# A change to a kernel

A Trainium2 kernel in Tile for eight cores. Each change is traced through the code before it is run; then its result is given, and at the end why.

## The inputs

From the reference program:

~~~python
D_MODEL = 1024
BATCH = 1
SEQ = 1024
DEPTH = 1
LRU_WIDTH = 5 * D_MODEL // 4
LRU_BLOCKS = 16
LRU_BLOCK = LRU_WIDTH // LRU_BLOCKS
CONV_WIDTH = 4
LRU_C = 8.0
RW_HEAD = 64
RW_WIDTH = D_MODEL
RW_HEADS = RW_WIDTH // RW_HEAD
RW_DECAY_LORA = 64
RW_AAA_LORA = 64
RW_MV_LORA = 32
RW_GATE_LORA = 160
RW_LN_EPS = 64e-5
ATT_HEAD = 64
ATT_HEADS = D_MODEL // ATT_HEAD
ATT_KV_HEADS = ATT_HEADS // 4
ATT_GROUP = ATT_HEADS // ATT_KV_HEADS
ATT_WIDTH = ATT_HEADS * ATT_HEAD
KV_WIDTH = ATT_KV_HEADS * ATT_HEAD
WINDOW = 128
BLOCK = 128
D_FF = -(-8 * D_MODEL // (3 * 256)) * 256
N_BRANCH = 3
RMS_EPS = 1e-6
QK_EPS = 1e-6
NEG_INF = -1e30
RW_SIZES = (RW_WIDTH, RW_WIDTH, RW_WIDTH, RW_DECAY_LORA, RW_AAA_LORA, RW_GATE_LORA)
RW_COLS = sum(RW_SIZES)
RW_POINTS = tuple(int(v) for v in np.cumsum(RW_SIZES)[:-1])
IN_SIZES = (LRU_WIDTH, LRU_WIDTH, RW_COLS, ATT_WIDTH, KV_WIDTH, KV_WIDTH, N_BRANCH * D_MODEL)
IN_COLS = sum(IN_SIZES)
~~~

The reference program's inputs, by name, type and shape, before any split over the cores:

~~~text
x: bfloat16 [1, 1024, 1024]
c: bfloat16 [1, 1024]
w_ada: bfloat16 [1, 1024, 6144]
b_ada: bfloat16 [1, 6144]
w_in: bfloat16 [1, 1024, 10528]
conv_w: bfloat16 [1, 4, 1280]
conv_b: bfloat16 [1, 1280]
lru_wa: bfloat16 [1, 16, 80, 80]
lru_ba: bfloat16 [1, 1280]
lru_wx: bfloat16 [1, 16, 80, 80]
lru_bx: bfloat16 [1, 1280]
lru_lambda: bfloat16 [1, 1280]
w_lru_o: bfloat16 [1, 1280, 1024]
rw_mu: bfloat16 [1, 3360]
rw_w0: bfloat16 [1, 1024]
rw_w2: bfloat16 [1, 64, 1024]
rw_a0: bfloat16 [1, 1024]
rw_a2: bfloat16 [1, 64, 1024]
rw_g2: bfloat16 [1, 160, 1024]
rw_kk: bfloat16 [1, 1024]
rw_ka: bfloat16 [1, 1024]
rw_rk: bfloat16 [1, 1024]
rw_ln_w: bfloat16 [1, 1024]
rw_ln_b: bfloat16 [1, 1024]
rw_v0: bfloat16 [0, 1024]
rw_v1: bfloat16 [0, 1024, 32]
rw_v2: bfloat16 [0, 32, 1024]
w_rw_o: bfloat16 [1, 1024, 1024]
q_gain: bfloat16 [1, 64]
k_gain: bfloat16 [1, 64]
sinks: bfloat16 [1, 16]
w_att_o: bfloat16 [1, 1024, 1024]
w_out: bfloat16 [1, 1024, 1024]
w_ffn_in: bfloat16 [1, 1024, 5632]
w_ffn_out: bfloat16 [1, 2816, 1024]
~~~

## The kernel

This version passes the check below.

~~~python
import math
import ml_dtypes
import numpy as np
import concourse.bass as bass
from concourse import mybir
from concourse.kernels.custom_comms.mesh import (
    tile_mesh_allgather_device,
    tile_mesh_alltoall_device,
)
BF = mybir.dt.bfloat16
F = mybir.dt.float32
A = mybir.AluOpType
AF = mybir.ActivationFunctionType
AX = mybir.AxisListType
GROUPS = [list(range(8))]
E8 = ("core_a", "core_b", "hbm")
def input_shard_spec():
    v = (None, E8)
    return {
        "c": (None, E8),
        "w_ada": (None, E8, None),
        "conv_w": (None, None, E8),
        "conv_b": v, "lru_ba": v, "lru_bx": v, "lru_lambda": v,
        "lru_wa": (None, E8, None, None),
        "lru_wx": (None, E8, None, None),
        "rw_w0": v, "rw_a0": v, "rw_kk": v, "rw_ka": v, "rw_rk": v, "rw_ln_w": v, "rw_ln_b": v,
        "rw_w2": (None, None, E8), "rw_a2": (None, None, E8), "rw_g2": (None, None, E8),
        "sinks": (None, E8),
    }
def _consts():
    p = np.arange(128)
    q = p % 64
    t = np.arange(64)
    cols = {}
    cols["ident"] = np.eye(128)
    cols["m1"] = np.concatenate([(q[:, None] < t[None]), (q[:, None] <= t[None])], 1)
    cols["mlow"] = q[:, None] > t[None]
    cols["idc"] = q[:, None] == t[None]
    for n in (1, 2, 4, 8, 16, 32):
        same = (q[:, None] // (2 * n)) == (t[None] // (2 * n))
        low = same & ((q[:, None] // n) % 2 == 1) & ((t[None] // n) % 2 == 0)
        up = same & ((t[None] // n) % 2 == 1) & ((q[:, None] // n) % 2 == 0)
        cols["lo%d" % n] = low
        cols["up%d" % n] = up
    bo = (p[:, None] // 64) == (p[None] // 64)
    cols["bones"] = bo
    cols["cen"] = np.eye(128) - bo / 64.0
    cols["hones"] = (p[:, None] // 64) == np.arange(2)[None]
    cols["hmean"] = ((p[:, None] // 64) == np.arange(2)[None]) / 64.0
    cols["dup"] = q[:, None] == q[None]
    kj = np.arange(256)
    ok = (kj[None] <= p[:, None] + 128) & (kj[None] > p[:, None])
    cols["amask"] = np.where(ok, 0.0, -1e30)
    off, arr, o = {}, [], 0
    for k, a in cols.items():
        a = np.asarray(a, dtype=np.float32)
        off[k] = (o, a.shape[1])
        arr.append(a)
        o += a.shape[1]
    if o % 2:
        arr.append(np.zeros((128, 1), np.float32))
    return off, np.concatenate(arr, 1).astype(ml_dtypes.bfloat16)
def kernel(tc, ins, outs):
    nc = tc.nc
    V, S, G, T = nc.vector, nc.scalar, nc.gpsimd, nc.tensor
    mm = lambda o, l, r, st=True, sp=True: T.matmul(o, lhsT=l, rhs=r, start=st, stop=sp, skip_group_check=True)
    pid = nc.partition_id()
    off, carr = _consts()
    cd = nc.inline_tensor(carr, name="kconsts")
    from contextlib import ExitStack
    with ExitStack() as es:
        cp = es.enter_context(tc.sbuf_pool(name="cp", bufs=1))
        mp = es.enter_context(tc.sbuf_pool(name="mp", bufs=1))
        pp = es.enter_context(tc.psum_pool(name="pp", bufs=1))
        early = ExitStack()
        wk = early.enter_context(tc.sbuf_pool(name="wk", bufs=1))
        cnt = [0]
        def nm(s):
            cnt[0] += 1
            return "%s_%d" % (s, cnt[0])
        def C(shape, dt=BF, n="c"):
            x = nm(n)
            return cp.tile(shape, dt, name=x, tag=x)
        def at(kb, shape, n="w"):
            return mp.tile(shape, BF, name=nm(n), offset=int(kb * 1024))
        def W(n="t", p=128):
            return wk.tile([p, 512], BF, name=nm(n), tag="b1", bufs=17)
        def W4(n="f", p=128):
            return wk.tile([p, 512], F, name=nm(n), tag="f2", bufs=2)
        def K2(shape, dt=BF, n="k2"):
            return wk.tile(shape, dt, name=nm(n), tag="k2", bufs=9)
        def K4(shape, dt=BF, n="k4"):
            return wk.tile(shape, dt, name=nm(n), tag="k4", bufs=4)
        def PA(shape=(128, 512), dt=F):
            return pp.tile(list(shape), dt, name=nm("pa"), tag="pa", bufs=3)
        def PR(shape=(128, 512), dt=F):
            return pp.tile(list(shape), dt, name=nm("pr"), tag="pr", bufs=4)
        def PY(shape=(128, 512), dt=F):
            return pp.tile(list(shape), dt, name=nm("py"), tag="py", bufs=1)
        def act(o, i, f, scale=1.0, bias=0.0, **kw):
            S.activation(out=o, in_=i, func=f, scale=scale, bias=bias, **kw)
        def tt(o, a, b, op=A.mult, e=None):
            (e or V).tensor_tensor(out=o, in0=a, in1=b, op=op)
        def ts(o, a, s1, s2=None, op0=A.mult, op1=None, e=None):
            if s2 is None:
                (e or V).tensor_scalar(out=o, in0=a, scalar1=s1, scalar2=None, op0=op0)
            else:
                (e or V).tensor_scalar(out=o, in0=a, scalar1=s1, scalar2=s2, op0=op0, op1=op1)
        def stt(o, a, s, b, op0, op1):
            V.scalar_tensor_tensor(out=o, in0=a, scalar=s, in1=b, op0=op0, op1=op1)
        def after(inst, prev, sync=False):
            dc = mybir.DependencyClass
            tc.add_manual_dep(inst.ins, prev.ins.name, mybir.DependencyInfo(dc.Sync if sync else dc.NoSync, mybir.DependencyReason.DATA), reason="order")
        cur = [None]
        def scope(name):
            if cur[0] is not None:
                cur[0].__exit__(None, None, None)
            cur[0] = nc.named_scope(name) if name else None
            if name:
                cur[0].__enter__()
        scope("loads")
        sd = nc.sync.dma_start
        cact = C([128, 1], BF, "cin")
        sd(out=cact[:], in_=ins["c"][:, :].rearrange("o p -> p o"))
        wa1 = at(32.5, [128, 2048])
        nc.scalar.dma_start(out=wa1[:], in_=ins["w_ada"][0, :, 0:2048])
        identt = C([128, 128], BF, "ident")
        sd(out=identt[:], in_=cd[:, off["ident"][0]:off["ident"][0] + 128])
        ident = identt[:]
        xs = [at(16.5 + 4 * i, [128, 2, 1024], "x") for i in range(4)]
        def xload(i, e):
            e.dma_start(out=xs[i][:], in_=ins["x"][0, i * 256:i * 256 + 256, :].rearrange("(a p) d -> p a d", p=128))
        xload(0, nc.sync)
        xload(1, nc.scalar)
        PV = C([19, 128], BF, "pv")
        V.memset(PV[:], 0.0)
        mu = ins["rw_mu"]
        PB = C([48, 128], BF, "pb")
        sd(out=PB[:], in_=ins["b_ada"][0].rearrange("(j p) -> j p", p=128))
        sd(out=PV[0:3, :], in_=mu[0, 0:3072].rearrange("(a r c) -> a r c", a=3, r=8)[:, bass.ds(pid, 1), :].rearrange("a r c -> a (r c)"))
        sd(out=PV[10:12, :], in_=mu[0, 3072:3328].rearrange("(a c) -> a c", a=2))
        sd(out=PV[12:13, 0:32], in_=mu[:, 3328:3360])
        xload(2, nc.sync)
        for q, k in enumerate(["rw_w0", "rw_a0", "rw_kk", "rw_ka", "rw_rk", "rw_ln_w", "rw_ln_b"]):
            sd(out=PV[3 + q:4 + q, :], in_=ins[k][:, :])
        xload(3, nc.sync)
        for q, k in ((13, "q_gain"), (14, "k_gain")):
            for j in range(2):
                sd(out=PV[q:q + 1, 64 * j:64 * j + 64], in_=ins[k][:, :])
        win = ins["w_in"][0]
        def wload(kb, pieces, width, eng):
            w = at(kb, [128, 8, width], "win")
            o = 0
            for start, n in pieces:
                eng.dma_start(out=w[:, :, o:o + n], in_=win[:, bass.ds(start, n)].rearrange("(k p) c -> p k c", p=128))
                o += n
            return w
        w_rkv = wload(41, [(2560 + 1024 * j + pid * 128, 128) for j in (1, 0, 2)], 384, nc.sync)
        w_lora = wload(36.5, [(5632, 288)], 288, nc.sync)
        consts = C([128, carr.shape[1] - 128], BF, "consts")
        sd(out=consts[:], in_=cd[:, 128:carr.shape[1]])
        K = lambda k: consts[:, off[k][0] - 128:off[k][0] - 128 + off[k][1]]
        idc = K("idc")
        w2a2 = C([128, 128], BF, "w2a2")
        sd(out=w2a2[0:64, :], in_=ins["rw_w2"][0])
        sd(out=w2a2[64:128, :], in_=ins["rw_a2"][0])
        g2w = C([128, 2, 128], BF, "g2w")
        sd(out=g2w[:, 0, :], in_=ins["rw_g2"][0, 0:128, :])
        sd(out=g2w[0:32, 1, :], in_=ins["rw_g2"][0, 128:160, :])
        w_lru = wload(16.5, [(pid * 160, 160), (1280 + pid * 160, 160)], 320, nc.sync)
        PL = C([16, 80], BF, "pl")
        sd(out=PL[0:8, :], in_=ins["conv_w"][0].rearrange("j (b c) -> (j b) c", b=2))
        for q, k in enumerate(["conv_b", "lru_ba", "lru_bx", "lru_lambda"]):
            sd(out=PL[8 + 2 * q:10 + 2 * q, :], in_=ins[k][0].rearrange("(b c) -> b c", b=2))
        lwa = C([80, 2, 80], BF, "lwa")
        lwx = C([80, 2, 80], BF, "lwx")
        sd(out=lwa[:], in_=ins["lru_wa"][0].rearrange("b i j -> i b j"))
        sd(out=lwx[:], in_=ins["lru_wx"][0].rearrange("b i j -> i b j"))
        snk = C([128, 2], BF, "snk")
        sd(out=snk[:], in_=ins["sinks"][:, :].to_broadcast([128, 2]))
        pid2 = pid // 2
        w_qkv = wload(21.5, [(5920 + pid * 128, 128), (6944 + pid2 * 64, 64), (7200 + pid2 * 64, 64)], 256, nc.sync)
        w_gate = wload(25.5, [(7456 + 1024 * j + pid * 128, 128) for j in range(3)], 384, nc.sync)
        wa2 = at(32.5, [128, 4096])
        sd(out=wa2[:], in_=ins["w_ada"][0, :, 2048:6144])
        mhalf = C([128, 16], F, "mhalf")
        V.memset(mhalf[:], -0.5)
        scope("mod")
        cs = C([128, 1], BF, "cs")
        cth = C([128, 1], F, "cth")
        act(cth[:], cact[:], AF.Tanh, scale=0.5)
        ts(cth[:], cth[:], 0.5, 0.5, A.mult, A.add)
        tt(cs[:], cth[:], cact[:])
        mod = C([128, 48], F, "mod")
        badaT = C([128, 48], F, "badaT")
        def bada(prev):
            pt = PR([128, 48], BF)
            after(T.transpose(pt[:], PB[:], ident[0:48, 0:48]), prev)
            V.tensor_copy(out=badaT[:], in_=pt[:])
        def modpart(w, j0, n):
            pm = PA([128, n])
            for j in range(n):
                last = mm(pm[:, j:j + 1], w[:, 128 * j:128 * j + 128], cs[:])
            mp = C([128, n], F, "mp")
            V.tensor_copy(out=mp[:], in_=pm[:])
            if j0 == 0:
                bada(last)
            mg = C([128, 8, n], F, "mg")
            tile_mesh_allgather_device(tc, mg[:], mp[:], "R p f -> S p R f", replica_groups=GROUPS)
            V.tensor_reduce(out=mod[:, j0:j0 + n], in_=mg[:].rearrange("p r f -> p f r"), axis=AX.X, op=A.add)
            tt(mod[:, j0:j0 + n], mod[:, j0:j0 + n], badaT[:, j0:j0 + n], A.add)
        modpart(wa1, 0, 16)
        ts(mod[:, 8:16], mod[:, 8:16], 1.0, op0=A.add)
        scope("xT")
        hT = mp.tile([128, 8, 1032], BF, name="hT", offset=0)
        G.memset(hT[:, :, 0:8], 0.0)
        ssq = C([128, 8], F, "ssq")
        rst = C([128, 8], F, "rst")
        def xstat(t):
            for u in (t, t + 1):
                junk = K2([128, 1024])
                act(junk[:], xs[u // 2][:, u % 2, :], AF.Square, accum_out=ssq[:, u:u + 1])
            ts(rst[:, t:t + 2], ssq[:, t:t + 2], 1.0 / 1024, 1e-6, A.mult, A.add)
            tt(rst[:, t:t + 2], rst[:, t:t + 2], mhalf[:, 0:2], A.pow, e=G)
        def xtile(t):
            xn = K2([128, 1024])
            ts(xn[:], xs[t // 2][:, t % 2, :], rst[:, t:t + 1])
            pt = (PA if t % 2 else PR)([128, 8, 128], BF)
            for k in range(8):
                T.transpose(pt[:, k, :], xn[:, 128 * k:128 * k + 128], ident)
            o = hT[:, :, 8 + 128 * t:136 + 128 * t]
            if t % 4 == 3:
                S.copy(out=o, in_=pt[:])
            else:
                V.tensor_copy(out=o, in_=pt[:])
        def affine(n):
            for k in range(8):
                o = hT[:, k, 8 + 512 * n:520 + 512 * n]
                if k == 3:
                    act(o, o, AF.Identity, scale=mod[:, 8 + k:9 + k], bias=mod[:, k:k + 1])
                else:
                    ts(o, o, mod[:, 8 + k:9 + k], mod[:, k:k + 1], A.mult, A.add, e=G if k in (1, 5) else V)
        for t in range(0, 8, 2):
            xstat(t)
        for t in range(4):
            xtile(t)
        affine(0)
        for t in range(4, 8):
            xtile(t)
        affine(1)
        scope("vecs")
        PVT = C([128, 19], F, "pvt")
        pt = PA([128, 19], BF)
        T.transpose(pt[:, 0:18], PV[0:18, :], ident[0:18, 0:18])
        V.tensor_copy(out=PVT[:, 0:18], in_=pt[:, 0:18])
        col = lambda j: PVT[:, j:j + 1]
        OMU = C([128, 13], F, "omu")
        ts(OMU[:], PVT[:, 0:13], -1.0, 1.0, A.mult, A.add)
        HV = C([128, 8], F, "hv")
        ts(HV[:, 0:2], PVT[:, 3:5], 0.5)
        ts(HV[:, 2:3], col(5), -1.0)
        ts(HV[:, 3:4], col(6), -0.5, 1.0, A.mult, A.add)
        ts(HV[:, 4:5], col(6), 0.5)
        ts(HV[:, 5:6], col(13), 0.125)
        rkb = C([128, 128], BF, "rkb")
        PLT = C([80, 16], F, "plt")
        spl = C([80, 8], F, "spl")
        SPH = C([80, 4], F, "sph")
        HB = C([80, 4], F, "hb")
        def lvecs():
            pt = PA([80, 16], BF)
            T.transpose(pt[:], PL[:], ident[0:16, 0:16])
            V.tensor_copy(out=PLT[:], in_=pt[:])
            lam = PLT[:, 14:16]
            ts(spl[:, 0:2], lam, -1.0)
            tt(spl[:, 2:4], lam, spl[:, 0:2], A.max)
            act(spl[:, 4:6], spl[:, 2:4], AF.Exp, scale=-1.0)
            act(spl[:, 4:6], spl[:, 4:6], AF.Ln, bias=1.0)
            ts(spl[:, 0:2], spl[:, 0:2], 0.0, op0=A.max)
            tt(spl[:, 6:8], spl[:, 4:6], spl[:, 0:2], A.add)
            ts(SPH[:, 0:2], spl[:, 6:8], -4.0)
            ts(SPH[:, 2:4], spl[:, 6:8], -8.0)
            ts(HB[:], PLT[:, 10:14], 0.5)
        scope("lora")
        hown = wk.tile([128, 8, 130], BF, name="hown", tag="lora6")
        V.tensor_copy(out=hown[:, :, 0:129], in_=hT[:, :, bass.ds(pid * 128 + 7, 129)])
        lsend = C([128, 3, 128], BF, "lsend")
        G.memset(lsend[:], 0.0)
        for m, (c0, cw) in enumerate(((0, 128), (128, 128), (256, 32))):
            ps = PA([128, 129])
            for k in range(8):
                mm(ps[0:cw, :], w_lora[:, k, c0:c0 + cw], hown[:, k, 0:129], k == 0, k == 7)
            t1 = wk.tile([128, 128], F, name=nm("lt"), tag="lt", bufs=2)
            t2 = wk.tile([128, 128], F, name=nm("lt"), tag="lt2", bufs=2)
            act(t1[0:cw, :], ps[0:cw, 0:128], AF.Copy if False else AF.Identity, scale=col(10 + m)[0:cw])
            stt(t2[0:cw, :], ps[0:cw, 1:129], OMU[0:cw, 10 + m:11 + m], t1[0:cw, :], A.mult, A.add)
            if m == 0:
                act(lsend[0:64, 0, :], t2[0:64, :], AF.Tanh)
                V.tensor_copy(out=lsend[64:128, 0, :], in_=t2[64:128, :])
            else:
                act(t1[0:cw, :], t2[0:cw, :], AF.Tanh, scale=0.5)
                ts(lsend[0:cw, m, :], t1[0:cw, :], 0.5, 0.5, A.mult, A.add)
        lora = wk.tile([128, 8, 3, 128], BF, name="lora", tag="lora6")
        tile_mesh_allgather_device(
            tc, lora[:].rearrange("p r m t -> p r (m t)"), lsend[:].rearrange("p m t -> p (m t)"),
            "R p f -> S p R f", replica_groups=GROUPS)
        def hslice(k, n):
            return hT[:, k, 8 + 512 * n:520 + 512 * n]
        def proj(w, c0, cw, n):
            ps = PA([128, 512])
            for k in range(8):
                mm(ps[0:cw, :], w[:, k, c0:c0 + cw], hslice(k, n), k == 0, k == 7)
            return ps
        scope("rw")
        carry = C([128, 4], BF, "carry")
        G.memset(carry[:], 0.0)
        scanm = C([128, 512], BF, "scanm")
        G.memset(scanm[:], 1.0)
        G.memset(scanm[:].rearrange("p (c t) -> p c t", t=64)[:, :, 0:1], 0.0)
        DEC = -0.5 * math.exp(-0.5)
        Sall = C([128, 17, 64], BF, "Sall")
        ybs = K2([128, 8, 128], BF, "ybs")
        st = [dict(), dict()]
        def prep(g):
            d = st[g]
            for idx, (nme, mr) in enumerate((("k", 1), ("r", 0), ("v", 2))):
                ps = proj(w_rkv, 128 * idx, 128, g)
                lt = wk.tile([128, 514], BF, name=nm("lerp"), tag="lerp", bufs=3)
                G.tensor_copy(out=lt[:, 0:1], in_=carry[:, idx:idx + 1])
                act(lt[:, 1:513], ps[:], AF.Identity, scale=col(mr))
                o = W(nme)
                stt(o[:], ps[:], OMU[:, mr:mr + 1], lt[:, 0:512], A.mult, A.add)
                if g == 0:
                    G.tensor_copy(out=carry[:, idx:idx + 1], in_=lt[:, 512:513])
                yield
                d[nme] = o
            kk0 = W("kk0")
            ts(kk0[:], d["k"][:], HV[:, 2:3])
            sq = W("sq")
            tt(sq[:], kk0[:], kk0[:])
            pss = PR([128, 8])
            for i in range(4):
                mm(pss[:, 2 * i:2 * i + 2], sq[:, 128 * i:128 * i + 128], K("hones"))
            rn = wk.tile([128, 8], F, name=nm("rn"), tag="rn", bufs=2)
            ts(rn[:], pss[:], 1e-24, op0=A.max)
            rnb = wk.tile([128, 8], BF, name=nm("rnb"), tag="rnb", bufs=2)
            tt(rnb[:], rn[:], mhalf[:, 0:8], A.pow, e=G)
            yield
            if g == 0:
                ts(rkb[:], K("bones"), col(7))
            psw = PR()
            mm(psw[:], w2a2[0:64, :], lora[0:64, 4 * g:4 * g + 4, 0, :])
            ld = W4("ld")
            act(ld[:], psw[:], AF.Tanh, scale=0.5, bias=HV[:, 0:1])
            ts(ld[:], ld[:], DEC, DEC, A.mult, A.add)
            psa = PR()
            mm(psa[:], w2a2[64:128, :], lora[64:128, 4 * g:4 * g + 4, 0, :])
            tha = W("tha")
            act(tha[:], psa[:], AF.Tanh, scale=0.5, bias=HV[:, 1:2])
            L = ld
            V.tensor_tensor_scan(out=L[:], data0=scanm[:], data1=ld[:], initial=0.0, op0=A.mult, op1=A.add)
            yield
            P = wk.tile([128, 8, 65], BF, name=nm("P"), tag="P", bufs=2)
            G.memset(P[:, :, 0:1], 1.0)
            act(P[:, :, 1:65], L[:].rearrange("p (c t) -> p c t", t=64), AF.Exp)
            Pi = W("Pi")
            act(Pi[:], L[:], AF.Exp, scale=-1.0)
            d["P"] = P
            ka = W("ka")
            ts(ka[:], tha[:], HV[:, 4:5], HV[:, 3:4], A.mult, A.add, e=G)
            tt(ka[:], d["k"][:], ka[:], e=G)
            na = tha
            ts(na[:], tha[:], -0.5, -0.5, A.mult, A.add)
            yield
            prn = PR()
            for i in range(4):
                for h in range(2):
                    mm(prn[64 * h:64 * h + 64, 128 * i:128 * i + 128], rnb[:, 2 * i + h:2 * i + h + 1].to_broadcast([128, 64]), ident)
            nkk = kk0
            tt(nkk[:], prn[:], kk0[:])
            AR = wk.tile([128, 2, 8, 64], BF, name=nm("AR"), tag="AR", bufs=2)
            ch = lambda x: x[:].rearrange("p (c t) -> p c t", t=64)
            tt(AR[:, 0, :, :], ch(nkk), P[:, :, 0:64])
            tt(na[:], na[:], nkk[:])
            bt = W("bt")
            tt(bt[:], na[:], Pi[:])
            tt(AR[:, 1, :, :], ch(d["r"]), P[:, :, 1:65])
            kt = Pi
            rk = d["r"]
            tt(rk[:], d["r"][:], ka[:], e=G)
            tt(kt[:], ka[:], Pi[:])
            d.update(AR=AR, bt=bt, kt=kt, rk=rk)
            yield
        def prep2(g):
            d = st[g]
            rk = d["rk"]
            psg = PR()
            mm(psg[:], g2w[:, 0, :], lora[:, 4 * g:4 * g + 4, 1, :], True, False)
            mm(psg[:], g2w[0:32, 1, :], lora[0:32, 4 * g:4 * g + 4, 2, :], False, True)
            G1 = W("G1")
            act(G1[:], psg[:], AF.Identity, scale=col(8))
            gg = W("gg")
            S.copy(out=gg[:], in_=psg[:])
            psb = PR()
            mm(psb[:], rkb[:], rk[:])
            B1 = W("B1")
            tt(B1[:], psb[:], d["v"][:])
            stt(B1[:], B1[:], col(9), gg[:], A.add, A.mult)
            d.update(G1=G1, B=B1)
            yield
        HS = (slice(0, 64), slice(64, 128))
        def amats(g):
            d = st[g]
            AR, bt, kt = d["AR"], d["bt"], d["kt"]
            mk = lambda n: wk.tile([128, 8, 128], BF, name=nm(n), tag=n, bufs=2)
            ABt, AKt = mk("ABt"), mk("AKt")
            Ab = wk.tile([128, 8, 64], BF, name=nm("Ab"), tag="Ab", bufs=2)
            m1 = K("m1").unsqueeze(1).to_broadcast([128, 4, 128])
            ml = K("mlow").unsqueeze(1).to_broadcast([128, 4, 64])
            def pairs(p, src, h):
                for i in range(4):
                    for j in range(2):
                        c = 2 * i + j
                        mm(p[HS[j], i, :].rearrange("p (a t) -> p a t", a=2), src[HS[h], 64 * c:64 * c + 64], AR[HS[h], :, c, :])
            for h in range(2):
                p1 = PR([128, 4, 128])
                pairs(p1, bt, h)
                tt(ABt[:, 4 * h:4 * h + 4, :], p1[:], m1)
                if h:
                    yield
            for h in range(2):
                p1 = PR([128, 4, 64])
                for i in range(4):
                    for j in range(2):
                        c = 2 * i + j
                        mm(p1[HS[j], i, :], AR[HS[h], 0, c, :], bt[HS[h], 64 * c:64 * c + 64])
                tt(Ab[:, 4 * h:4 * h + 4, :], p1[:], ml)
                if h:
                    yield
            for h in range(2):
                p1 = PR([128, 4, 128])
                pairs(p1, kt, h)
                tt(AKt[:, 4 * h:4 * h + 4, :], p1[:], m1)
                if h:
                    yield
            d.update(ABt=ABt, AKt=AKt, Ab=Ab)
            for nme, src in (("btok", lambda i: bt[:, 128 * i:128 * i + 128]),
                             ("ktok", lambda i: kt[:, 128 * i:128 * i + 128]),
                             ("vtok", lambda i: d["v"][:, 128 * i:128 * i + 128])):
                pt = PR([128, 4, 128], BF)
                for i in range(4):
                    T.transpose(pt[:, i, :], src(i), ident)
                o = wk.tile([128, 4, 128], BF, name=nm(nme), tag=nme, bufs=2)
                S.copy(out=o[:], in_=pt[:])
                d[nme] = o
            yield
            R = wk.tile([128, 8, 128], BF, name=nm("R"), tag="RW", bufs=3)
            pt = PR([128, 4, 128], BF)
            for i in range(4):
                T.transpose(pt[:, i, :], AR[:, 0, 2 * i:2 * i + 2, :].rearrange("p c t -> p (c t)"), ident)
            S.copy(out=R[:, :, 0:64].rearrange("p (h i) k -> p i h k", h=2), in_=pt[:].rearrange("p i (h k) -> p i h k", h=2))
            pk = PR([128, 8, 64])
            for b in range(8):
                h, i = b // 4, b % 4
                for j in range(2):
                    mm(pk[HS[j], b, :], AKt[HS[j], b, 0:64], d["vtok"][HS[j], i, HS[h]])
            S.copy(out=R[:, :, 64:128], in_=pk[:])
            d["R"] = R
            yield
        def inverse(g):
            d = st[g]
            ABt, Ab = d["ABt"], d["Ab"]
            bc = lambda k: K(k).unsqueeze(1).to_broadcast([128, 8, 64])
            t8 = lambda n, b=2: wk.tile([128, 8, 64], BF, name=nm(n), tag=n, bufs=b)
            Tm, Tt = t8("Tm", 3), t8("Tt", 3)
            tt(Tm[:], Ab[:], bc("lo1"))
            tt(Tm[:], Tm[:], bc("idc"), A.add)
            tt(Tt[:], ABt[:, :, 0:64], bc("up1"))
            tt(Tt[:], Tt[:], bc("idc"), A.add)
            for n in (2, 4, 8, 16, 32):
                Al = t8("Al", 2)
                tt(Al[:], ABt[:, :, 0:64], bc("up%d" % n), e=G if n > 2 else V)
                px = PR([128, 8, 64])
                for b in range(8):
                    for j in range(2):
                        js = slice(64 * j, 64 * j + 64)
                        mm(px[js, b, :], Al[js, b, :], Tm[js, b, :])
                X = t8("X", 2)
                S.copy(out=X[:], in_=px[:])
                yield
                Tt2 = t8("Tt", 3)
                p2 = PR([128, 8, 64])
                for b in range(8):
                    for j in range(2):
                        js = slice(64 * j, 64 * j + 64)
                        mm(p2[js, b, :], X[js, b, :], Tt[js, b, :])
                if n < 32:
                    Tm2 = t8("Tm", 3)
                    p1 = PR([128, 8, 64])
                    for b in range(8):
                        for j in range(2):
                            js = slice(64 * j, 64 * j + 64)
                            mm(p1[js, b, :], Tt[js, b, :], X[js, b, :])
                    tt(Tm2[:], p1[:], Tm[:], A.add)
                    Tm = Tm2
                tt(Tt2[:], p2[:], Tt[:], A.add)
                Tt = Tt2
                yield
            d["Tt"] = Tt
        def apply(g):
            d = st[g]
            WU = wk.tile([128, 8, 128], BF, name=nm("WU"), tag="RW", bufs=3)
            for hf in range(2):
                p = PR([128, 4, 128])
                for q in range(4):
                    b = 4 * hf + q
                    for j in range(2):
                        mm(p[HS[j], q, :], d["Tt"][HS[j], b, :], d["R"][HS[j], b, :])
                (V.tensor_copy if hf else S.copy)(out=WU[:, 4 * hf:4 * hf + 4, :], in_=p[:])
            yield
            Gt = wk.tile([128, 8, 64], BF, name=nm("Gt"), tag="Gt", bufs=2)
            Qt = wk.tile([128, 8, 64], BF, name=nm("Qt"), tag="Qt", bufs=2)
            H = W("H")[:].rearrange("p (c v) -> p c v", v=64)
            Y0 = W("Y0")[:].rearrange("p (c v) -> p c v", v=64)
            P = d["P"]
            par = lambda x, j: x.rearrange("p (i j) t -> p i j t", j=2)[:, :, j, :]
            for j in range(2):
                js = HS[j]
                pg = PR([128, 4, 64])
                ph = PR([128, 4, 64])
                for i in range(4):
                    for h in range(2):
                        b = 4 * h + i
                        mm(pg[HS[h], i, :], WU[js, b, 0:64], d["btok"][js, i, HS[h]])
                        mm(ph[HS[h], i, :], d["btok"][js, i, HS[h]], WU[js, b, 64:128], True, False)
                        mm(ph[HS[h], i, :], d["ktok"][js, i, HS[h]], d["vtok"][js, i, HS[h]], False, True)
                tt(par(Gt[:], j), pg[:], idc.unsqueeze(1).to_broadcast([128, 4, 64]), A.add)
                tt(par(H, j), ph[:], par(P[:], j)[:, :, 64:65].to_broadcast([128, 4, 64]))
            yield
            for j in range(2):
                js = HS[j]
                pq = PR([128, 4, 64])
                p0 = PR([128, 4, 64])
                for i in range(4):
                    for h in range(2):
                        b = 4 * h + i
                        mm(pq[HS[h], i, :], WU[js, b, 0:64], d["ABt"][js, b, 64:128])
                        mm(p0[HS[h], i, :], WU[js, b, 64:128], d["ABt"][js, b, 64:128], True, False)
                        mm(p0[HS[h], i, :], d["vtok"][js, i, HS[h]], d["AKt"][js, b, 64:128], False, True)
                tt(par(Qt[:], j), pq[:], par(d["AR"][:, 1, :, :], j), A.add)
                S.copy(out=par(Y0, j), in_=p0[:])
            d.update(Gt=Gt, Qt=Qt, H=H, Y0=Y0)
            yield
        def scan(g):
            d = st[g]
            Gt, Qt, H = d["Gt"], d["Qt"], d["H"]
            py = PY([128, 8, 64])
            d["py"] = py
            for c in range(8):
                gc = 8 * g + c
                if gc == 0:
                    V.tensor_copy(out=Sall[:, 1, :], in_=H[:, 0, :])
                    V.memset(Sall[:, 0, :], 0.0)
                else:
                    ps = PR([128, 64])
                    for h in range(2):
                        mm(ps[HS[h], :], Gt[HS[h], c, :], Sall[HS[h], gc, :])
                    stt(Sall[:, gc + 1, :], ps[:], d["P"][:, c, 64:65], H[:, c, :], A.mult, A.add)
                for h in range(2):
                    mm(py[HS[h], c, :], Sall[HS[h], gc, :], Qt[HS[h], c, :])
                yield
        def post(g):
            d = st[g]
            yb = W("yb")
            tt(yb[:].rearrange("p (c t) -> p c t", t=64), d["py"][:], d["Y0"], A.add)
            pc = PR()
            mm(pc[:], K("cen"), yb[:])
            sq = W("ysq")
            act(sq[:], pc[:], AF.Square)
            yc = W("yc")
            V.tensor_copy(out=yc[:], in_=pc[:])
            yield
            pv = PR([128, 8])
            for i in range(4):
                mm(pv[:, 2 * i:2 * i + 2], sq[:, 128 * i:128 * i + 128], K("hmean"))
            rn = wk.tile([128, 8], F, name=nm("rn"), tag="rn", bufs=2)
            ts(rn[:], pv[:], 64e-5, op0=A.add)
            rnb = wk.tile([128, 8], BF, name=nm("rnb"), tag="rnb", bufs=2)
            tt(rnb[:], rn[:], mhalf[:, 0:8], A.pow, e=G)
            prn = PR()
            for i in range(4):
                for h in range(2):
                    mm(prn[64 * h:64 * h + 64, 128 * i:128 * i + 128], rnb[:, 2 * i + h:2 * i + h + 1].to_broadcast([128, 64]), ident)
            y1 = W("y1")
            tt(y1[:], yc[:], d["G1"][:])
            y2 = W("y2")
            tt(y2[:], prn[:], y1[:])
            tt(ybs[:, 4 * g:4 * g + 4, :].rearrange("p s t -> p (s t)"), y2[:], d["B"][:], A.add)
            yield
        YB = C([128, 8, 128], BF, "YB")
        def sect(name, gen):
            for _ in gen:
                yield name
        def par2(*gens):
            gens = list(gens)
            while gens:
                for q in list(gens):
                    try:
                        yield next(q)
                    except StopIteration:
                        gens.remove(q)
        def group(g):
            yield from sect("amats%d" % g, amats(g))
            yield from sect("inverse%d" % g, inverse(g))
            yield from sect("apply%d" % g, apply(g))
        def rwkv():
            yield from sect("prep0", prep(0))
            yield from sect("prep1", prep(1))
            yield from par2(group(0), group(1))
            yield from sect("prep2", prep2(0))
            yield from sect("prep2", prep2(1))
            yield from sect("scan0", scan(0))
            yield from par2(sect("scan1", scan(1)), sect("post0", post(0)))
            yield from sect("post1", post(1))
            tile_mesh_alltoall_device(tc, YB[:], ybs[:], replica_groups=GROUPS)
        YA = C([128, 8, 2, 128], BF, "YA")
        def lru():
            lx = K4([80, 2, 1032], BF, "lx")
            G.memset(lx[:, :, 0:8], 0.0)
            for b in range(2):
                for n in range(2):
                    ps = proj(w_lru, 80 * b, 80, n)
                    S.copy(out=lx[:, b, 8 + 512 * n:520 + 512 * n], in_=ps[0:80, :])
                    yield
            lvecs()
            dg = C([80, 8, 80], BF, "dg")
            for q in range(8):
                ts(dg[:, q, :], ident[0:80, 0:80], PLT[:, q:q + 1], e=G)
            yas = K4([128, 8, 2, 128], BF, "yas")
            G.memset(yas[64:128, :, :, :], 0.0)
            for b in range(2):
                for n in range(2):
                    ps = proj(w_lru, 160 + 80 * b, 80, n)
                    act(yas[0:80, 4 * n:4 * n + 4, b, :], ps[0:80, :].rearrange("p (s t) -> p s t", t=128), AF.Gelu_apprx_tanh)
                    yield
            lstate = C([80, 2], F, "lstate")
            for n in range(2):
                sl = slice(512 * n, 512 * n + 512)
                xa, gx, ga, a2 = K2([80, 2, 512]), K2([80, 2, 512]), K4([80, 2, 512], F), K4([80, 2, 512], F)
                for b in range(2):
                    ps = PA()
                    for j in range(4):
                        mm(ps[0:80, :], dg[:, 2 * j + b, :], lx[:, b, 5 + j + 512 * n:517 + j + 512 * n], j == 0, j == 3)
                    act(xa[:, b, :], ps[0:80, :], AF.Identity, bias=PLT[:, 8 + b:9 + b])
                    yield
                for b in range(2):
                    ps = PA()
                    mm(ps[0:80, :], lwa[:, b, :], xa[:, b, :])
                    act(ga[:, b, :], ps[0:80, :], AF.Tanh, scale=0.5, bias=HB[:, b:b + 1])
                    ps = PA()
                    mm(ps[0:80, :], lwx[:, b, :], xa[:, b, :])
                    act(gx[:, b, :], ps[0:80, :], AF.Tanh, scale=0.5, bias=HB[:, 2 + b:3 + b])
                    yield
                for b in range(2):
                    act(a2[:, b, :], ga[:, b, :], AF.Exp, scale=SPH[:, 2 + b:3 + b], bias=SPH[:, 2 + b:3 + b])
                    act(ga[:, b, :], ga[:, b, :], AF.Exp, scale=SPH[:, b:b + 1], bias=SPH[:, b:b + 1])
                yield
                ts(gx[:], gx[:], 0.5, 0.5, A.mult, A.add, e=G)
                tt(gx[:], gx[:], xa[:], e=G)
                mu_ = xa
                act(mu_[:], a2[:], AF.Sqrt, scale=-1.0, bias=1.0)
                tt(gx[:], gx[:], mu_[:])
                hh = a2
                for b in range(2):
                    V.tensor_tensor_scan(out=hh[:, b, :], data0=ga[:, b, :], data1=gx[:, b, :], initial=lstate[:, b:b + 1] if n else 0.0, op0=A.mult, op1=A.add)
                    if n == 0:
                        V.tensor_copy(out=lstate[:, b:b + 1], in_=hh[:, b, 511:512])
                    tt(yas[0:80, 4 * n:4 * n + 4, b, :], hh[:, b, :].rearrange("p (s t) -> p s t", t=128), yas[0:80, 4 * n:4 * n + 4, b, :])
                yield
            tile_mesh_alltoall_device(tc, YA[:].rearrange("p r b t -> p r (b t)"), yas[:].rearrange("p s b t -> p s (b t)"), replica_groups=GROUPS)
        YC = C([128, 8, 128], BF, "YC")
        def att():
            snkf = C([128, 2], F, "snkf")
            V.tensor_copy(out=snkf[:], in_=snk[:])
            qn = K2([128, 1024], BF, "qn")
            kn = K2([128, 1024], BF, "kn")
            kvs = K2([128, 1024], BF, "kvs")
            for n in range(2):
                sl = slice(512 * n, 512 * n + 512)
                for which, dst, gcol in ((0, qn, HV[:, 5:6]), (1, kn, col(14))):
                    ps = proj(w_qkv, 128 * which, 128, n)
                    if which:
                        S.copy(out=kvs[:, sl], in_=ps[:])
                        ps = PA()
                        mm(ps[:], K("dup")[0:64, :], kvs[0:64, sl])
                    rw_ = K2([128, 2, 512], BF, "raw")
                    raw, sq = rw_[:, 0, :], rw_[:, 1, :]
                    yield
                    act(raw, ps[:], AF.Identity, scale=gcol)
                    act(sq, ps[:], AF.Square)
                    pv = PA([128, 8])
                    for i in range(4):
                        mm(pv[:, 2 * i:2 * i + 2], sq[:, 128 * i:128 * i + 128], K("hmean"))
                    rn = wk.tile([128, 8], F, name=nm("rn"), tag="rn3", bufs=2)
                    ts(rn[:], pv[:], 1e-6, op0=A.add)
                    rnb = wk.tile([128, 8], BF, name=nm("rnb"), tag="rnb3", bufs=2)
                    tt(rnb[:], rn[:], mhalf[:, 0:8], A.pow, e=G)
                    yield
                    prn = PA()
                    for i in range(4):
                        for h in range(2):
                            mm(prn[64 * h:64 * h + 64, 128 * i:128 * i + 128], rnb[:, 2 * i + h:2 * i + h + 1].to_broadcast([128, 64]), ident)
                    tt(dst[:, sl], prn[:], raw)
                    yield
            vt = C([128, 8, 64], BF, "vt")
            pt = PA([128, 8, 64], BF)
            for i in range(8):
                T.transpose(pt[:, i, :], kvs[64:128, 128 * i:128 * i + 128], ident[64:128, 64:128])
            V.tensor_copy(out=vt[:], in_=pt[:])
            yield
            mx = C([128, 16], F, "mx")
            rs = C([128, 16], F, "rs")
            nsm = C([128, 16], F, "nsm")
            den = C([128, 16], F, "den")
            ycs = K2([128, 8, 128], BF, "ycs")
            for n2 in range(4):
                ns = (2 * n2, 2 * n2 + 1)
                pss_ = [PA([128, 2, 256]) for h in range(2)]
                for h in range(2):
                    mm(pss_[h][:], ident, K("amask").unsqueeze(1).to_broadcast([128, 2, 256]), True, False)
                    for a_, n in enumerate(ns):
                        w = 256 if n else 128
                        mm(pss_[h][:, a_, 256 - w:], qn[HS[h], 128 * n:128 * n + 128], kn[HS[h], 128 * n + 128 - w:128 * n + 128], False, True)
                yield
                pbs = []
                for h in range(2):
                    m2 = slice(4 * n2 + 2 * h, 4 * n2 + 2 * h + 2)
                    V.tensor_reduce(out=mx[:, m2], in_=pss_[h][:], axis=AX.X, op=A.max)
                    ts(mx[:, m2], mx[:, m2], snkf[:, h:h + 1], op0=A.max)
                    ts(nsm[:, m2], mx[:, m2], -1.0)
                    pb = wk.tile([128, 2, 256], BF, name=nm("pb"), tag="pb", bufs=2)
                    for a_, n in enumerate(ns):
                        q = 4 * n2 + 2 * h + a_
                        w = 256 if n else 128
                        act(pb[:, a_, 256 - w:], pss_[h][:, a_, 256 - w:], AF.Exp, bias=nsm[:, q:q + 1], accum_out=rs[:, q:q + 1])
                    act(den[:, m2], nsm[:, m2], AF.Exp, bias=snkf[:, h:h + 1])
                    tt(den[:, m2], den[:, m2], rs[:, m2], A.add)
                    V.reciprocal(out=den[:, m2], in_=den[:, m2])
                    for a_, n in enumerate(ns):
                        q = 4 * n2 + 2 * h + a_
                        w = 256 if n else 128
                        ts(pb[:, a_, 256 - w:], pb[:, a_, 256 - w:], den[:, q:q + 1], e=G)
                    pbs.append(pb)
                yield
                pts = []
                for h in range(2):
                    pt = PA([128, 2, 2, 128], BF)
                    for a_, n in enumerate(ns):
                        for kb in (range(2) if n else (1,)):
                            T.transpose(pt[:, a_, kb, :], pbs[h][:, a_, 128 * kb:128 * kb + 128], ident)
                    pT = wk.tile([128, 2, 2, 128], BF, name=nm("pT"), tag="pT", bufs=2)
                    if n2:
                        S.copy(out=pT[:], in_=pt[:])
                    else:
                        S.copy(out=pT[:, 0, 1, :], in_=pt[:, 0, 1, :])
                        S.copy(out=pT[:, 1, :, :], in_=pt[:, 1, :, :])
                    pts.append(pT)
                yield
                po = PA([128, 2, 128])
                for h in range(2):
                    for a_, n in enumerate(ns):
                        kbs = range(2) if n else (1,)
                        for kb in kbs:
                            mm(po[HS[h], a_, :], vt[:, n - 1 + kb, :], pts[h][:, a_, kb, :], kb == kbs[0], kb == 1)
                S.copy(out=ycs[:, 2 * n2:2 * n2 + 2, :], in_=po[:])
                yield
            tile_mesh_alltoall_device(tc, YC[:], ycs[:], replica_groups=GROUPS)
        GT = C([128, 8, 3, 128], BF, "GT")
        g2bc = C([128, 1024], BF, "g2bc")
        onesb = C([128, 128], BF, "onesb")
        xoT = C([128, 8, 128], BF, "xoT")
        def gates():
            gs = wk.tile([128, 8, 3, 128], BF, name="gs", tag="lora6")
            for gi in range(3):
                for n in range(2):
                    ps = proj(w_gate, 128 * gi, 128, n)
                    o = gs[:, 4 * n:4 * n + 4, gi, :]
                    act(o, ps[:].rearrange("p (s t) -> p s t", t=128), AF.Tanh, scale=0.5)
                    ts(o, o, 0.5, 0.5, A.mult, A.add, e=G)
                    yield
            tile_mesh_alltoall_device(tc, GT[:].rearrange("p r g t -> p r (g t)"), gs[:].rearrange("p r g t -> p r (g t)"), replica_groups=GROUPS)
        def mod2():
            modpart(wa2, 16, 32)
            ts(mod[:, 32:40], mod[:, 32:40], 1.0, op0=A.add)
            yield
            pb2 = [PA(), PA()]
            G.memset(onesb[:], 1.0)
            for k in range(8):
                dgk = wk.tile([128, 128], BF, name=nm("dgk"), tag="dgk", bufs=2)
                ts(dgk[:], ident, mod[:, 40 + k:41 + k])
                mm(pb2[k // 4][:, 128 * (k % 4):128 * (k % 4) + 128], onesb[:], dgk[:])
            for i in range(2):
                S.copy(out=g2bc[:, 512 * i:512 * i + 512], in_=pb2[i][:])
            yield
            xo = K2([128, 1024], BF, "xo")
            nc.sync.dma_start(out=xo[:], in_=ins["x"][0, bass.ds(pid * 128, 128), :])
            pt = PA([128, 8, 128], BF)
            for k in range(8):
                T.transpose(pt[:, k, :], xo[:, 128 * k:128 * k + 128], ident)
            V.tensor_copy(out=xoT[:], in_=pt[:])
            yield
        def filler():
            L, At, Ga = sect("lru", lru()), sect("att", att()), sect("gates", gates())
            for _ in range(4):
                yield next(L)
            yield from sect("mod2", mod2())
            yield from par2(L, At, Ga)
        def merge(main, fill, ratios):
            acc = 0.0
            for nme in main:
                scope("m_" + nme)
                acc += ratios.get(nme[:4], 1.0)
                while acc >= 1:
                    acc -= 1
                    x = next(fill, None)
                    if x is None:
                        acc = -1000
                    else:
                        scope("f_" + x)
            for x in fill:
                scope("f_" + x)
        merge(rwkv(), filler(), {"prep": 0.5, "amat": 0.8, "inve": 0.9, "appl": 0.8, "scan": 1.0, "post": 1.0})
        early.close()
        wk = es.enter_context(tc.sbuf_pool(name="late", bufs=1, reuse_waits="tile"))
        def ring2(shape, n="w"):
            return wk.tile(shape, BF, name=nm(n), tag="ring2", bufs=9)
        def C(shape, dt=BF, n="c"):
            x = nm(n)
            return wk.tile(shape, dt, name=x, tag=x)
        def W4(n="f", p=128):
            return wk.tile([p, 512], F, name=nm(n), tag="f2", bufs=3)
        scope("oproj")
        wla, wrw, wat, wou = [], [], [], []
        slots = [32.5, 40.5, 16.5, None]
        for i in range(4):
            w = ring2([80, 4, 1024], "wla") if slots[i] is None else at(slots[i], [80, 4, 1024], "wla")
            nc.sync.dma_start(out=w[:], in_=ins["w_lru_o"][0, 320 * i:320 * i + 320, :].rearrange("(b p) c -> p b c", p=80))
            wla.append(w)
        def w4(lst, src, places):
            for i, pl in enumerate(places):
                w = ring2([128, 4, 1024], "w4") if pl is None else at(pl, [128, 4, 1024], "w4")
                nc.sync.dma_start(out=w[:], in_=src[512 * i:512 * i + 512, :].rearrange("(b p) c -> p b c", p=128))
                lst.append(w)
        w4(wat, ins["w_att_o"][0], [24.5, 0])
        w4(wrw, ins["w_rw_o"][0], [8, None])
        w4(wou, ins["w_out"][0], [None, None])
        mixf = [C([128, 4, 128], F, "mixf") for _ in range(2)]
        mixT = C([128, 8, 128], BF, "mixT")
        def oproj(br, m4):
            ps = PA([128, 4, 128])
            for m in range(4):
                c0 = 512 * m4 + 128 * m
                if br == 0:
                    for kk in range(16):
                        mm(ps[:, m, :], wla[kk // 4][:, kk % 4, c0:c0 + 128], YA[0:80, kk // 2, kk % 2, :], kk == 0, kk == 15)
                else:
                    w, y = ((wat, YC), (wrw, YB))[br - 1]
                    for kk in range(8):
                        mm(ps[:, m, :], w[kk // 4][:, kk % 4, c0:c0 + 128], y[:, kk, :], kk == 0, kk == 7)
            g = GT[:, 4 * m4:4 * m4 + 4, (0, 2, 1)[br], :]
            if br == 0:
                tt(mixf[m4][:], ps[:], g)
            else:
                tmp = W4("mixtmp")
                tv = tmp[:].rearrange("p (m t) -> p m t", t=128)
                tt(tv, ps[:], g)
                tt(mixf[m4][:] if br == 1 else mixT[:, 4 * m4:4 * m4 + 4, :], mixf[m4][:], tv, A.add)
        for br in range(3):
            for m4 in range(2):
                oproj(br, m4)
        scope("wout")
        x1T = C([128, 8, 128], F, "x1T")
        x1Tb = C([128, 8, 128], BF, "x1Tb")
        sq2 = C([128, 8, 128], BF, "sq2")
        pss = PY([128, 1])
        for m in range(8):
            ps = PA([128, 128])
            for k in range(8):
                mm(ps[:], wou[k // 4][:, k % 4, 128 * m:128 * m + 128], mixT[:, k, :], k == 0, k == 7)
            stt(x1T[:, m, :], ps[:], mod[:, 16 + m:17 + m], xoT[:, m, :], A.mult, A.add)
            act(sq2[:, m, :], x1T[:, m, :], AF.Square)
            mm(pss[:], sq2[:, m, :], onesb[:, 0:1], m == 0, m == 7)
        r2 = C([128, 1], F, "r2")
        ts(r2[:], pss[:], 1.0 / 1024, 1e-6, A.mult, A.add)
        r2b = C([128, 1], BF, "r2b")
        tt(r2b[:], r2[:], mhalf[:, 0:1], A.pow, e=G)
        prb = PA([128, 128])
        mm(prb[:], r2b[:].to_broadcast([128, 128]), ident)
        h2 = C([128, 8, 128], BF, "h2")
        for m in range(8):
            t2 = wk.tile([128, 128], F, name=nm("h2t"), tag="h2t", bufs=3)
            stt(t2[:], x1T[:, m, :], mod[:, 32 + m:33 + m], prb[:], A.mult, A.mult)
            act(h2[:, m, :], t2[:], AF.Identity, bias=mod[:, 24 + m:25 + m])
        V.tensor_copy(out=x1Tb[:], in_=x1T[:])
        x1 = C([128, 1024], BF, "x1")
        pt = PA([128, 8, 128], BF)
        for k in range(8):
            T.transpose(pt[:, k, :], x1Tb[:, k, :], ident)
        V.tensor_copy(out=x1[:].rearrange("p (k d) -> p k d", d=128), in_=pt[:])
        scope("ffn")
        wfi = []
        for j in range(11):
            w = ring2([128, 8, 2, 256], "wfi")
            for gu in range(2):
                nc.sync.dma_start(out=w[:, :, gu, :], in_=ins["w_ffn_in"][0, :, 2816 * gu + 256 * j:2816 * gu + 256 * j + 256].rearrange("(k p) c -> p k c", p=128))
            wfi.append(w)
        wfo = []
        for i in range(6):
            n = 4 if i < 5 else 2
            w = ring2([128, n, 1024], "wfo")
            nc.sync.dma_start(out=w[:], in_=ins["w_ffn_out"][0, 512 * i:512 * i + 128 * n, :].rearrange("(b p) c -> p b c", p=128))
            wfo.append(w)
        hid = C([128, 22, 128], BF, "hid")
        for j in range(11):
            pg, pu = PA([128, 2, 128]), PR([128, 2, 128])
            for s in range(2):
                for k in range(8):
                    mm(pg[:, s, :], wfi[j][:, k, 0, 128 * s:128 * s + 128], h2[:, k, :], k == 0, k == 7)
                for k in range(8):
                    mm(pu[:, s, :], wfi[j][:, k, 1, 128 * s:128 * s + 128], h2[:, k, :], k == 0, k == 7)
            sg = wk.tile([128, 2, 128], BF, name=nm("sg"), tag="sg", bufs=3)
            act(sg[:], pg[:], AF.Silu)
            tt(hid[:, 2 * j:2 * j + 2, :], pu[:], sg[:])
        out = outs[0][0]
        for n in range(2):
            po = PR()
            for i in range(22):
                mm(po[:], hid[:, i, :], wfo[i // 4][:, i % 4, 512 * n:512 * n + 512], i == 0, i == 21)
            t3 = W4("t3")
            tt(t3[:], po[:], g2bc[:, 512 * n:512 * n + 512])
            of = C([128, 512], BF, "of")
            tt(of[:], t3[:], x1[:, 512 * n:512 * n + 512], A.add)
            oall = ring2([128, 8, 512], "oall")
            tile_mesh_allgather_device(tc, oall[:], of[:], "R p f -> S p R f", replica_groups=GROUPS)
            nc.sync.dma_start(out=out[:, 512 * n:512 * n + 512].rearrange("(r p) f -> p r f", p=128), in_=oall[:])
        scope(None)
~~~

## The check

Each version is built for the chip and then run in the instruction-level simulator with its race detector on. The run must end, and the outputs must be finite and agree with the reference within bounds. A version can fail by a data race, a semaphore race, a deadlock, NaN or inf, wrong values, a read of memory that it has not written, or a refusal by the build. The simulator fills memory that was never written with NaN and refuses most reads of bytes that still belong to an earlier tile. Tile gives a tile its slot at its first write; tiles of one tag take their slots in the order in which the code first writes them, while other ready work may be reordered; a deadlock over slots is found when the kernel is built. The race detector takes semaphore waits and drains, with what follows from them, as order. Queue order serves between TensorE's matmuls and transposes, except in the row-tile case below; on another engine it does not order a compute instruction's write after an earlier compute instruction's read, whatever the distance. It also counts as data races, when nothing orders them, two engines on one PSUM bank and 32-partition quadrant, reads included; two matmuls from different row tiles of one tiling mode into one bank and quadrant; and two Pool instructions in which different Q7 cores both read or both write the same 16 partitions, the cores being counted from each operand's start partition. A wait on an engine's compute instruction covers its earlier compute instructions. Most reads of SBUF or PSUM bytes last written under another tensor's name are refused, padding included.

## Change 1, to the kernel above

~~~diff
--- before.py
+++ after.py
@@ -599,7 +599,10 @@
             yield
         YB = C([128, 8, 128], BF, "YB")
         def sect(name, gen):
-            for _ in gen:
+            while True:
+                scope(name)
+                if next(gen, 0) == 0:
+                    return
                 yield name
         def par2(*gens):
             gens = list(gens)
@@ -818,7 +821,6 @@
         def merge(main, fill, ratios):
             acc = 0.0
             for nme in main:
-                scope("m_" + nme)
                 acc += ratios.get(nme[:4], 1.0)
                 while acc >= 1:
                     acc -= 1
@@ -826,10 +828,12 @@
                     if x is None:
                         acc = -1000
                     else:
-                        scope("f_" + x)
+                        pass
             for x in fill:
-                scope("f_" + x)
-        merge(rwkv(), filler(), {"prep": 0.5, "amat": 0.8, "inve": 0.9, "appl": 0.8, "scan": 1.0, "post": 1.0})
+                pass
+        ET = mybir.EngineType
+        with tc.manual_schedule(engines={ET.PE, ET.Activation, ET.DVE}):
+            merge(rwkv(), filler(), {"prep": 0.5, "amat": 0.8, "inve": 0.9, "appl": 0.8, "scan": 1.0, "post": 1.0})
         early.close()
         wk = es.enter_context(tc.sbuf_pool(name="late", bufs=1, reuse_waits="tile"))
         def ring2(shape, n="w"):
~~~

### Trace

1. The hunks in order.
 - `sect`: a `while True` loop replaces `for _ in gen`; `scope(name)` runs before each `next(gen, 0)`. No buffer, bank or semaphore is touched.
 - `merge`: the three scope calls go; two `pass` lines take their places.
 - The call to `merge` is put inside `with tc.manual_schedule(engines={ET.PE, ET.Activation, ET.DVE})`. It touches no shape or index, but it covers every instruction of `rwkv()` and `filler()`, so every tag first written there: `b1`, `k2`, `k4`, `pa`, `pr`, `py`, `RW`, `lora6` and the others. Pool and the DMA queues are not in the set.

2. Does the new `sect` drop or double a step? The generators use bare `yield`, so `next(gen, 0)` gives `None`, and `None == 0` is false; the name is yielded. At exhaustion the default 0 comes back and `return` ends the generator. There are as many steps as before, so the interleaving of `merge` is unchanged. Scopes are only labels. Closed.

3. What does the `with` line mean? Its body is not printed. The argument names three engines and the word is manual scheduling; the reading taken is that PE, ACT and DVE each keep the order in which the code issues their instructions. Before the change, other ready work could go ahead of an instruction that lacked a slot; that freedom is now gone on these three. The question for each tag is then whether a first write waits on a release that sits later on an engine queue behind that same write.

4. Tag `py`, bufs=1. `scan(0)` fills `d["py"]`, and `post(0)` reads it with `tt(yb[:]..., d["py"][:], ...)`. In `par2(sect("scan1", scan(1)), sect("post0", post(0)))` the first step of `scan(1)` comes first, so in code order PE reaches `mm(py[HS[h], c, :], ...)` of the second tile before the DVE read of the first. Does it lock? PE stops at that matmul. DVE has before it only `stt(Sall[:, gc + 1, :], ps[:], ...)`, whose `ps` matmuls precede the stop on PE, and then the `yb` add, whose inputs come from `scan(0)` and `apply(0)`. DVE gets there and the slot is released. Closed under per-engine order.

5. Tag `pa`, bufs=3. `att` holds one tile across a `yield` (`ps` before `act(raw, ps[:], ...)`) and two in `pss_ = [PA([128, 2, 256]) for h in range(2)]`. Between two steps of `att` come single `proj` tiles of `gates`, single tiles of `lru` (the `lwa` tile is read by its `act` before the `lwx` tile is written) and filler-free steps of the groups, which use `PR`. The peak is at most 2 + 1 = 3 with slots taken from a free pool. `mod2` holds `pb2`, two tiles, and ends before `att` starts. Closed on a free pool.

6. Tag `pr`, bufs=4: each step reads its `PR` tiles before its `yield`; the largest set is `p2` with `p1`, `pg` with `ph`, or `pq` with `p0`. These fit four slots. Closed.

7. Tag `lora6`. Three tiles carry it: `hown`, `lora` and `gs`. None gives `bufs`, so the pool's `bufs=1` holds: one slot, sized to 8*3*128*2 = 6144 bytes. `hown` is last read by the lora projections, so `lora` can follow it. `gs` needs `lora` to be released. Who reads `lora` last? `prep(g)` reads `lora[0:64, ...]` and `lora[64:128, ...]`, but `prep2(g)` reads it too: `mm(psg[:], g2w[:, 0, :], lora[:, 4 * g:4 * g + 4, 1, :], True, False)` and the matmul after it. In `rwkv()` both `prep2` calls come after `par2(group(0), group(1))`. The release therefore waits for PE matmuls of `prep2(1)`.

8. Where does the first write to `gs` fall? The first trips of `merge`: `prep` has 3 + 4 = 7 yields, so the two preps give 14 main steps at 0.5 each, which is 7 filler steps: four of `lru` and the three of `mod2`. Then the `amats` steps at 0.8: main step 15 makes acc 0.8; step 16 makes 1.6, filler 8 (`L`), rest 0.6; step 17 makes 1.4, filler 9 (`At`), rest 0.4; step 18 makes 1.2, filler 10 (`Ga`). Main step 18 is the second `amats` step of group 1. So the first `gates` step, with `act(o, ps[:].rearrange(...), AF.Tanh, scale=0.5)` into `gs`, is issued on ACT there, long before `prep2`: the `amats`, `inverse` and `apply` steps of both groups are mostly still to come.

9. Can PE reach `prep2(1)` while ACT is stopped at that write? ACT instructions behind it in code order include `S.copy(out=o[:], in_=pt[:])` for `btok`, `ktok`, `vtok` (fourth `amats` step), and `S.copy(out=X[:], in_=px[:])` in `inverse`. PE in its order must issue `mm(p2[js, b, :], X[js, b, :], Tt[js, b, :])` before the `psg` matmuls, and that needs `X`. Even earlier, `mm(pk[HS[j], b, :], AKt..., d["vtok"]...)` needs the `vtok` copy from ACT. So PE waits for ACT's copy, that copy waits behind the `gs` activation, that activation waits for the `lora6` slot, and the slot waits for PE's `psg` matmuls. The cycle is closed.

10. Could anything break the cycle? `lora` cannot be released early, as its tile has accessors in `prep2`. A second slot does not exist. DVE or Pool work does not help, since both ends of the cycle are PE and ACT. The earlier version escaped because ACT could run the later copies while the `gs` write waited for its slot, and PE could move `prep2` on. The middle and last trips add nothing needed: the first `Ga` step is enough.

11. Other places, briefly. No operand, shape or address is new, so there is no new operand rule to check and no growth of space. Pool stays free, and the first `gs` write is on ACT, so its freedom does not matter. Semaphores remain generated by Tile from the same dependencies, so no race is suggested.

12. Ranking. The `lora6` cycle is certain once ACT and PE keep code order, and is met when slots are assigned, at build. The only open point is the unprinted meaning of `manual_schedule`; if it were a mere hint, the old reordering would remain. The forecast is a deadlock over the single slot shared by `lora` and `gs`.

Verdict before the run: it deadlocks (chance of passing: 11 in 100).

### Result

The version deadlocked.

~~~text
concourse.bass_interp.DeadlockException: Deadlock detected!
Tile wla_448_2775 (needed by I-2776, InstDMACopy from kernel.py::851) is waiting for a slot of tag 'offset=16896 bytes=8192 bufs=1 align_bytes=32' of pool 'mp' (bufs=1); live tiles on the bytes of that tag's free slots: win_15_160, win_20_175.
Tile w4_450_2779 (needed by I-2780, InstDMACopy from kernel.py::856) is waiting for a slot of tag 'offset=25088 bytes=8192 bufs=1 align_bytes=32' of pool 'mp' (bufs=1); live tiles on the bytes of that tag's free slots: win_20_175, win_21_179.
Tile w4_451_2781 (needed by I-2782, InstDMACopy from kernel.py::856) is waiting for a slot of tag 'offset=0 bytes=8192 bufs=1 align_bytes=32' of pool 'mp' (bufs=1); live tiles on the bytes of that tag's free slots: hT_229.
Tile w4_452_2783 (needed by I-2784, InstDMACopy from kernel.py::856) is waiting for a slot of tag 'offset=8192 bytes=8192 bufs=1 align_bytes=32' of pool 'mp' (bufs=1); live tiles on the bytes of that tag's free slots: hT_229.
Tile gs_942 (needed by I-952, InstActivation from kernel.py::101) is waiting for a slot of tag 'lora6' of pool 'wk' (bufs=1); all of that tag's slots are held by lora_437.
If the tiles on a line above must be live at the same time, raise bufs= for their tag or give some of them another tag.
If tiles on the same bytes must be live at the same time, give one of them other bytes, for example with offset= or a larger ring window.
Core 0, ins I-953, InstTensorScalarPtr from kernel.py::108 deadlocked waiting for instruction I-952, InstActivation from kernel.py::101 to complete in instruction I-953
Core 0, ins I-985, InstActivation from kernel.py::101 deadlocked waiting for instruction I-952, InstActivation from kernel.py::101 to start in instruction I-985
Core 0, ins I-1014, InstTensorCopy from kernel.py::454 deadlocked waiting for instruction I-985, InstActivation from kernel.py::101 to start in instruction I-1014
[cut]
~~~

## Trying a fix

Steps 7 to 10 hold: gs_942 waits for tag lora6, held by lora_437, and I-952, its activation, stops I-985 and I-1014. A repair can give gs bytes independent of prep2. Those of w_rkv, 6144 at offset 41 KiB, are idle after prep(1) and add no space.

~~~diff
--- before.py
+++ after.py
@@ -784,5 +784,5 @@
         xoT = C([128, 8, 128], BF, "xoT")
         def gates():
-            gs = wk.tile([128, 8, 3, 128], BF, name="gs", tag="lora6")
+            gs = at(41, [128, 8, 3, 128], "gs")
             for gi in range(3):
                 for n in range(2):
~~~

Every reader of w_rkv precedes gs in code order, so ACT need not await prep2. The second wla tile follows gs on those bytes. The main risk is py: its second tile stops PE before post(0). By the count of merge, filler step 47 lies between them, and it is att's eighteenth, matmuls only, so DVE can still reach the yb add. The other tags stay within bufs in code order. Hidden scheduler behaviour remains the doubt. Chance of passing: 83 in 100.

The patched version passed the check.

The pass confirms that the patch cures the fault: `gs` no longer waits for `lora`, and the three engines stay pinned. It was not run on a chip. It gives up an overlap: the second `wla` load, at 40.5 KiB, must now also wait for the last use of `gs`. The run does not test the forecast's count for `py` by itself. Another place to mend would be the order of `prep2` and `gates`; no run tried it.

## Why change 1 failed

The rule comes from the check: a tile takes its slot at its first write, so while no slot of the tag is free, a pinned engine must not meet that write before work of its own that the slot's release needs. That the three engines are pinned to code order is a reading of an unprinted body, which the message bears out for ACT. What protected the tag before the change was likely that later ACT work could overtake the waiting write.

On a chip. The build stops while the instructions are being ordered, so no program exists and nothing reaches a chip.

The trace in hindsight. The forecast was right, and by the real cause; steps 7 to 9 decided it and hold. Steps 3 and 12 rested on the unprinted body of `manual_schedule`; the result settles that doubt for ACT, whose order it shows. Step 10's account of why the earlier version escaped is an inference, not run. Step 4 skipped the filler step between `scan(1)` and `post(0)`; that is filler step 47, which issues only matmuls of `att`, so its closing stands, and the patched version passed with that order kept.

To carry over. When a change pins engines to code order, check each tag, of one slot or more, at each point where all its slots may be held: find the last uses of the tiles that hold them, and see whether the first write of the next tile comes, on a pinned engine, before work of that engine that every release needs.
